# A change to a kernel

A Trainium2 kernel in Tile. Each change is traced through the code before it is run; then its result is given, and at the end why.

## The inputs

From the reference program:

~~~python
D_MODEL = 1024
BATCH = 1
SEQ = 1024
DEPTH = 2
DEC_BATCH = 8
DEC_SEQ = 1
PAST_LEN = 8192
PAGE_SIZE = 128
N_CONV_LAYERS = (DEPTH + 1) // 2
N_SSM_LAYERS = DEPTH // 2
CONV_WIDTH = 31
EXPAND = 2
D_INNER = EXPAND * D_MODEL
HEAD_DIM_SSM = 64
N_HEADS_SSM = D_INNER // HEAD_DIM_SSM
N_GROUPS_SSM = 8
HEADS_PER_GROUP = N_HEADS_SSM // N_GROUPS_SSM
D_STATE = 128
SSM_CONV_WIDTH = 4
SSM_CONV_DIM = D_INNER + 2 * N_GROUPS_SSM * D_STATE
SSM_IN_DIM = D_INNER + SSM_CONV_DIM + N_HEADS_SSM
CHUNK = 128
D_FF = ((8 * D_MODEL // 3 + 255) // 256) * 256
PLE_DIM = 256
EPS = 1e-6
kernel_name = "hybrid_conformer_mamba2_decode_step"
~~~

The reference program's inputs, by name, type and shape:

~~~text
x_prompt: float32 [1, 1024, 1024]
x_sample: float32 [8, 1, 1024]
p_prompt: float32 [2, 1, 1024, 256]
p_sample: float32 [2, 8, 1, 256]
state_conv_mixer: float32 [1, 8, 30, 1024]
state_ssm: float32 [1, 8, 32, 64, 128]
state_ssm_conv: float32 [1, 8, 3, 4096]
g_mix: float32 [2, 1024]
g_ffn: float32 [2, 1024]
g_ple: float32 [2, 1024]
g_final: float32 [1024]
cv_w_pw1: float32 [1, 1024, 2048]
cv_b_pw1: float32 [1, 2048]
cv_w_dw: float32 [1, 31, 1024]
cv_b_dw: float32 [1, 1024]
cv_ln_g: float32 [1, 1024]
cv_ln_b: float32 [1, 1024]
cv_w_pw2: float32 [1, 1024, 1024]
cv_b_pw2: float32 [1, 1024]
ssm_w_in: float32 [1, 1024, 6176]
ssm_w_conv: float32 [1, 4, 4096]
ssm_b_conv: float32 [1, 4096]
ssm_dt_bias: float32 [1, 32]
ssm_a_log: float32 [1, 32]
ssm_d: float32 [1, 32]
ssm_norm_g: float32 [1, 2048]
ssm_w_out: float32 [1, 2048, 1024]
ffn_w_gate: float32 [2, 1024, 2816]
ffn_w_up: float32 [2, 1024, 2816]
ffn_w_down: float32 [2, 2816, 1024]
ple_w_proj: float32 [2, 256, 1024]
ple_w_gate: float32 [2, 1024, 1024]
~~~

## The kernel

This version passes the check below. Parts that the changes do not touch are left out, as marked.

~~~python
from contextlib import ExitStack
from itertools import chain
import concourse.bass as bass
import concourse.tile as tile
from concourse import mybir
from concourse._compat import with_exitstack
F32 = mybir.dt.float32
F32R = mybir.dt.float32r
AF = mybir.ActivationFunctionType
ALU = mybir.AluOpType
AX = mybir.AxisListType
PSUM = bass.MemoryType.PSUM
DRAM = bass.MemoryType.DRAM
P = 128
D = 1024
KT = D // P
SEQ = 1024
NS = 8
T = SEQ + NS
DFF = 2816
CW = 31
NH = 32
# ... lines 23 to 28 stand in the diff
NF = DFF // P
FF_CHUNKS = (4, 4, 4, 4, 3, 3)
EPS = 1e-6
TAPPED = ()
SCALED_LATER = (0, 1, 2)
FILL = (2, 4, 4)
BANDS = (1, 2, 3)
WEB = 6
LOWG = ()
BANDED = tuple(m for m in range(KT) if m not in TAPPED)
VEC = {}
def _vec(name, n):
    VEC[name] = (sum(v[1] for v in VEC.values()), n)
for _name, _n in (("g_mix", 16), ("g_ffn", 16), ("g_ple", 16), ("g_final", 8), ("b_pw1", 16),
                  ("b_dw", 8), ("ln_g", 8), ("ln_b", 8), ("b_pw2", 8),
# ... lines 44 to 47 left out
def trunk_kernel(ctx: ExitStack, tc: tile.TileContext, I, O):
    nc = tc.nc
    V, S, G, TE = nc.vector, nc.scalar, nc.gpsimd, nc.tensor
    const = ctx.enter_context(tc.tile_pool(name="const", bufs=1))
    wp = ctx.enter_context(tc.tile_pool(name="wp", bufs=2))
    up = ctx.enter_context(tc.tile_pool(name="up", bufs=1, side="right"))
    dram = ctx.enter_context(tc.tile_pool(name="scr", bufs=1, space=DRAM))
    proj_d = [dram.tile([KT, P, T], F32, name=f"proj{i}") for i in range(2)]
    h_d = [dram.tile([KT, P, T], F32, name=f"h_d{i}") for i in range(2)]
    hid_d = [[dram.tile([P, T], F32, name=f"hid{i}_{f}") for f in range(NF)] for i in range(2)]
    r_d = dram.tile([KT, P, T], F32, name="r_d")
    y_d = [dram.tile([P, SEQ], F32, name=f"y_d{k}") for k in range(16)]
    ac_d = dram.tile([256 * P], F32, name="ac_d")
    bc_d = [dram.tile([NS * 256], F32, name=f"bc_d{g}") for g in range(NG)]
    vec = const.tile([P, NVEC], F32, name="vec")
    ident = const.tile([P, P], F32, name="ident")
    umask = const.tile([P, P], F32, name="umask")
    far = const.tile([P, P], F32, name="far")
    lraw = const.tile([P, P], F32, name="lraw")
    ones = const.tile([P, P], F32, name="ones")
    mean = const.tile([P, P], F32, name="mean")
    eps = const.tile([P, 1], F32, name="eps")
    V.memset(ones, 1.0)
    V.memset(mean, 1.0 / D)
# ... lines 72 to 77 stand in the diff
        nc.sync.dma_start(out=ident, in_=I["ident"])
        nc.sync.dma_start(out=umask, in_=I["umask"])
        nc.sync.dma_start(out=lraw, in_=I["lmask"])
        S.activation(out=far, in_=lraw, func=AF.Copy, scale=1e30)
    def col(name, i, n=1):
        o = VEC[name][0] + i
        return vec[:, o:o + n]
    def phases(t):
        v = t.rearrange("p (o c) -> p o c", c=PH)
        return v[:, :, :P], v[:, :, P]
    def as32(t):
        return t.bitcast(F32)
    def split(raw, hi, lo, scale=None, eng=V):
        if scale is None:
            S.activation(out=hi, in_=raw, func=AF.Copy)
            eng.tensor_tensor(out=lo, in0=raw, in1=as32(hi), op=ALU.subtract)
        else:
            S.activation(out=hi, in_=raw, func=AF.Copy, scale=scale)
            V.scalar_tensor_tensor(out=lo, in0=raw, scalar=scale, in1=as32(hi), op0=ALU.mult, op1=ALU.subtract)
    def slab(src, n, extra=None, bufs=2):
        raw = wp.tile([P, 1024], F32, name="wraw", tag="wraw")
        if extra is None:
            hi = wp.tile([P, 1024], F32R, name="whi", tag="whi")
            lo = wp.tile([P, 1024], F32R, name="wlo", tag="wlo")
        else:
            hi = extra.tile([P, 1024], F32R, name="xhi", tag="xhi", bufs=bufs)
            lo = extra.tile([P, 1024], F32R, name="xlo", tag="xlo", bufs=bufs)
        nc.sync.dma_start(out=raw[:, :n], in_=src)
        split(raw[:, :n], hi[:, :n], lo[:, :n])
        return hi[:, :n], lo[:, :n]
# ... lines 108 to 111 left out
    def product(out, w, m, xs, o, n):
        wh, wl = w
        k = len(xs)
        for i, (xh, xl) in enumerate(xs):
            mm3(out, wh[:, i, m:m + P], wl[:, i, m:m + P], xh[:, o:o + n], xl[:, o:o + n], i == 0, i == k - 1)
    def kview(w, k):
        return tuple(a.rearrange("p (k m) -> p k m", k=k) for a in w)
    queue = []
    def later(k, fn):
        queue.append([k, fn])
# ... lines 122 to 129 left out
    def behind(ins, *others):
        for x in others:
            tc.add_manual_dep(ins.ins, x.ins.name,
                              mybir.DependencyInfo(mybir.DependencyClass.NoSync, mybir.DependencyReason.DATA))
        return ins
    npool = []
    stats = []
    def open_norms(pool):
        npool[:] = [pool]
        stats[:] = [pool.tile([P, T], F32, name=f"stat{i}") for i in range(3)]
    class Norm:
        def __init__(self, ps):
            self.ps = ps
            self.acc = stats[0]
            stats[1], stats[2] = stats[2], stats[1]
            self.rstd = stats[1]
            self.seen = set()
            self.tail = None
        def add(self, x, o, n, eng=G, square=None):
            if square is not None:
                if o not in self.seen:
                    self.seen.add(o)
                    return square.tensor_tensor(out=self.acc[:, o:o + n], in0=x, in1=x, op=ALU.mult)
                sq = npool[0].tile([P, 384], F32, name="sq", tag="sq", bufs=2)
                square.tensor_tensor(out=sq[:, :n], in0=x, in1=x, op=ALU.mult)
            elif o not in self.seen:
                self.seen.add(o)
                return S.activation(out=self.acc[:, o:o + n], in_=x, func=AF.Square)
            else:
                sq = npool[0].tile([P, 384], F32, name="sq", tag="sq", bufs=2)
                self.squared = S.activation(out=sq[:, :n], in_=x, func=AF.Square)
            return eng.tensor_tensor(out=self.acc[:, o:o + n], in0=self.acc[:, o:o + n], in1=sq[:, :n], op=ALU.add)
        def add_last(self, x, n):
            sq = npool[0].tile([P, 384], F32, name="sq", tag="sq", bufs=2)
            S.activation(out=sq[:, :n], in_=x, func=AF.Square)
            self.tail = sq[:, :n]
        def finish(self, o, n):
            st = self.ps.tile([P, 512], F32, name="st", tag="st", bufs=1)
            TE.matmul(st[:, :n], lhsT=mean, rhs=self.acc[:, o:o + n], start=True, stop=self.tail is None)
            if self.tail is not None:
                TE.matmul(st[:, :n], lhsT=mean, rhs=self.tail, start=False, stop=True)
                self.tail = None
            r = self.rstd[:, o:o + n]
            root = S.activation(out=r, in_=st[:, :n], func=AF.Sqrt, bias=eps)
            return root, V.reciprocal(out=r, in_=r)
    def utile(k, dtype=F32R):
        return up.tile([P, T], dtype, name="u", tag="ua" if k < 4 else "ub", bufs=KT)
    U = [(utile(k), utile(k)) for k in range(KT)]
    def scaled_split(x, g, rstd, u, o, n, eng=V):
        uh, ul = u
        t = npool[0].tile([P, 384], F32, name="un", tag="un", bufs=2)
        V.scalar_tensor_tensor(out=t[:, :n], in0=x[:, o:o + n], scalar=g, in1=rstd[:, o:o + n],
                               op0=ALU.mult, op1=ALU.mult)
        split(t[:, :n], uh[:, o:o + n], ul[:, o:o + n], eng=eng)
    def ple_load(i, pt, stage, blocks=BLK, ks=(0, 1)):
        for o, n in blocks:
            for k in ks:
                raw = stage(k, o, n)
                nc.sync.dma_start(out=raw, in_=I["p"][i, k, :, o:o + n])
                split(raw, pt[k][0][:, o:o + n], pt[k][1][:, o:o + n])
    def ple_products(pool, ps, i, pt, tag, halves=(0, 1), w=None):
        for s in halves:
            w = w or kview(slab(I["w_proj"][i, s], 1024), 2)
            for mm in range(4):
                m = 4 * s + mm
                stg = pool.tile([P, T], F32, name="pstg", tag=tag, bufs=3 if tag == "v" else 2)
                for o, n in BLK:
                    a = ps.tile([P, 512], F32, name="a", tag="mm")
                    product(a[:, :n], w, mm * P, pt, o, n)
                    S.activation(out=stg[:, o:o + n], in_=a[:, :n], func=AF.Copy)
                nc.scalar.dma_start(out=proj_d[i][m], in_=stg)
                yield
            w = None
    OPS = ("B11", "B21", "T2", "T1", "T3", "T4", "B22")
    class Entry:
        def __init__(self, i, ps, xe):
            self.i, self.ps, self.xe = i, ps, xe
            self.rest = ExitStack()
            self.np = self.rest.enter_context(tc.tile_pool(name=f"fn{i}", bufs=1, side="right", reuse_waits="tile"))
            hb = self.rest.enter_context(tc.tile_pool(name=f"fb{i}", bufs=1, side="right", reuse_waits="tile"))
            self.tp = self.rest.enter_context(tc.tile_pool(name=f"ft{i}", bufs=1, side="right", reuse_waits="tile"))
            self.first = ExitStack()
            ha = self.first.enter_context(tc.tile_pool(name=f"fa{i}", bufs=1, side="right", reuse_waits="tile"))
            self.h = [[p.tile([P, HT], F32, name=f"h{x}{m}") for m in range(KT)] for x, p in (("b", hb), ("a", ha))][::-1]
            self.rstd = [None, None]
            self.acc = [None, None]
            self.X = [{}, {}]
        def add(self, j, m, b):
            i = self.i
            o = QT * b
            x = self.h[j][m][:, o:o + QT]
# ... lines 221 to 234 stand in the diff
                TE.matmul(st[:, :QT], lhsT=mean, rhs=self.acc[j][:, o:o + QT], start=True, stop=True)
                r = self.rstd[j][:, o:o + QT]
                S.activation(out=r, in_=st[:, :QT], func=AF.Sqrt, bias=eps)
                V.reciprocal(out=r, in_=r)
        def slot(self, j, op, x):
            if j == 0 and op != "T4":
                return self.xe.tile([P, T], F32R, name=f"x{op}{x}", tag="xe", bufs=12)
            if j == 0:
                tag = "ua"
            else:
                tag = "ua" if op in ("B11", "B21", "T2") else "ub"
            return up.tile([P, T], F32R, name=f"x{op}{x}", tag=tag, bufs=KT)
        def prepare(self, j):
            i, h, r = self.i, self.h[j], self.rstd[j]
            def scaled(name, k0):
                t = self.tp.tile([P, 4, HT], F32, name=name)
                for k in range(4):
                    V.scalar_tensor_tensor(out=t[:, k], in0=h[k0 + k], scalar=col("g_ffn", 8 * i + k0 + k), in1=r,
                                           op0=ALU.mult, op1=ALU.mult)
                return t[:, :, :QT], t[:, :, QT:]
            def operand(op, src):
                hi, lo = (self.slot(j, op, x).rearrange("p (k t) -> p k t", k=4) for x in "hl")
                split(src, hi, lo)
                self.X[j][op] = hi, lo
            b11, b12 = scaled("b1", 0)
            operand("B11", b11)
            b21, b22 = scaled("b2", 4)
            operand("B21", b21)
            V.tensor_tensor(out=b11, in0=b12, in1=b11, op=ALU.subtract)
            t2 = self.tp.tile([P, 4, QT], F32, name="t2")
            V.tensor_tensor(out=t2, in0=b22, in1=b11, op=ALU.subtract)
            operand("T2", t2)
            operand("T1", b11)
            V.tensor_tensor(out=b12, in0=b22, in1=b12, op=ALU.subtract)
            operand("T3", b12)
            V.tensor_tensor(out=b21, in0=b21, in1=t2, op=ALU.subtract)
            operand("T4", b21)
            operand("B22", b22)
    STEPS7 = (("A", "A11", "B11"), ("B", "A12", "B21"), ("A", "S2", "T2"), ("C", "S1", "T1"),
              ("A", "S3", "T3"), ("A", "A22", "T4"), ("C", "S4", "B22"))
    def gate_up(i, entry, ps):
        with ExitStack() as stack:
            def sub(name):
                return stack.enter_context(tc.tile_pool(name=f"{name}{i}", bufs=1, reuse_waits="tile"))
            def weights(f, pool):
                rg = wp.tile([P, 1024], F32, name="wraw", tag="wraw")
                ru = wp.tile([P, 1024], F32, name="wraw", tag="wraw")
                nc.sync.dma_start(out=rg, in_=I["w_gate"][i, f])
                nc.sync.dma_start(out=ru, in_=I["w_up"][i, f])
                W = {}
                def put(names, src, p, tag):
                    n = 512 * len(names)
                    hi, lo = (p.tile([P, n], F32R, name=f"{tag}{x}", tag=f"{tag}{x}") for x in "hl")
                    split(src, hi, lo)
                    for q, name in enumerate(names):
                        W[name] = tuple(t[:, 512 * q:512 * q + 512].rearrange("p (k m) -> p k m", k=4) for t in (hi, lo))
                hi, lo = wp.tile([P, 1024], F32R, name="whi", tag="whi"), wp.tile([P, 1024], F32R, name="wlo", tag="wlo")
                split(rg, hi, lo)
                for q, name in enumerate(("A11", "A12")):
                    W[name] = tuple(t[:, 512 * q:512 * q + 512].rearrange("p (k m) -> p k m", k=4) for t in (hi, lo))
# ... lines 295 to 298 left out
                V.tensor_tensor(out=s2, in0=s1, in1=rg[:, :512], op=ALU.subtract)
                put(("S2", "S1"), sa, pool, "wa")
                V.tensor_tensor(out=s3, in0=rg[:, :512], in1=ru[:, :512], op=ALU.subtract)
                V.tensor_tensor(out=s4, in0=rg[:, 512:], in1=s2, op=ALU.subtract)
# ... lines 303 to 305 left out
            def units(us):
                state = [dict() for _ in us]
                for bank_, a, x in STEPS7:
                    for (f, j, W), d in zip(us, state):
                        if bank_ not in d:
                            d[bank_] = ps.tile([P, 512], F32, name=f"p{bank_}", tag="mm")[:, :QT]
# ... lines 312 to 316 left out
                        xh, xl = entry.X[j][x]
# ... lines 318 to 321 left out
            def evict(f, j, d, a):
                pool = small[j % len(small)]
                def e(name):
                    return pool.tile([P, QT], F32, name=name)
# ... lines 326 to 328 left out
                elif a == "A12":
                    s = d["s1"] = e("s1")
                    V.tensor_tensor(out=s, in0=d["B"], in1=d["p1"], op=ALU.add)
                    S.activation(out=s, in_=s, func=AF.Silu)
# ... lines 333 to 339 left out
                elif a == "A22":
                    d["hid"] = pool.tile([P, HT], F32, name="hid")
                    V.tensor_tensor(out=d["hid"][:, :QT], in0=d["A"], in1=d["s1"], op=ALU.mult)
                elif a == "S4":
                    s = d["u2"]
                    V.tensor_tensor(out=s, in0=d["C"], in1=s, op=ALU.add)
                    S.activation(out=s, in_=s, func=AF.Silu)
                    V.tensor_tensor(out=d["hid"][:, QT:], in0=s, in1=d["u3"], op=ALU.mult)
                    nc.sync.dma_start(out=hid_d[i][f][:, HT * j:HT * j + HT], in_=d["hid"])
# ... lines 349 to 351 left out
            entry.finish(1)
            entry.prepare(1)
            units([(0, 0, W)])
            units([(0, 1, W)])
            entry.rest.close()
            pools.append(sub("gb"))
            small.append(sub("gf"))
# ... lines 359 to 361 left out
    def ffn(i, entry, ps, xs):
        gate_up(i, entry, ps)
        xs.close()
        hs = ExitStack()
        open_norms(hs.enter_context(tc.tile_pool(name=f"np{i}f", bufs=1, side="right", reuse_waits="tile")))
        hpool = hs.enter_context(tc.tile_pool(name=f"hp{i}f", bufs=1, side="right", reuse_waits="tile"))
        h = [hpool.tile([P, T], F32, name=f"h{m}") for m in range(KT)]
        with tc.tile_pool(name=f"ffn{i}", bufs=2, reuse_waits="tile") as pool:
            starts = [sum(FF_CHUNKS[:c]) for c in range(len(FF_CHUNKS))]
            last = len(FF_CHUNKS) - 1
            def hidden(c):
                out = []
                for f in range(starts[c], starts[c] + FF_CHUNKS[c]):
                    raw = pool.tile([P, T], F32, name="hraw", tag="hraw")
                    nc.sync.dma_start(out=raw, in_=hid_d[i][f])
                    hl = [pool.tile([P, T], F32R, name="hh", tag="hh", bufs=6) if c == last else
                          up.tile([P, T], F32R, name="hh", tag="ub" if c % 2 else "ua", bufs=KT) for _ in "hl"]
                    split(raw, *hl)
                    out.append(tuple(hl))
                return out
            def down(c, s, extra=None):
                k = FF_CHUNKS[c]
                o0 = starts[c] * P * D + s * P * k * 256
                src = I["w_down"][i, o0:o0 + P * k * 256].rearrange("(p x) -> p x", p=P)
                return kview(slab(src, k * 256, extra), k)
            def add_down(w, mm, m, hid, o, n):
                a = ps.tile([P, 512], F32, name="a", tag="mm")
                product(a[:, :n], w, mm * P, hid, o, n)
# ... lines 390 to 392 left out
            for m in range(KT):
                nc.sync.dma_start(out=h[m], in_=h_d[i][m])
            for c in range(last):
                for s in range(4):
                    w = down(c, s)
                    for mm in range(2):
                        for o, n in BLK:
                            add_down(w, mm, 2 * s + mm, hid, o, n)
# ... lines 401 to 404 left out
            with tc.tile_pool(name=f"ffx{i}", bufs=2, reuse_waits="tile") as xp:
                norm = Norm(ps)
                ws = []
                for o, n in BLK:
                    for m in range(KT):
                        if o == 0 and m % 2 == 0:
                            ws.append(down(last, m // 2, xp if m >= 4 else None))
                        add_down(ws[m // 2], m % 2, m, hid, o, n)
                        norm.add(h[m][:, o:o + n], o, n)
                        split(h[m][:, o:o + n], u[m][0][:, o:o + n], u[m][1][:, o:o + n],
                              scale=col("g_ple", 8 * i + m))
                    later(4, lambda o=o, n=n: norm.finish(o, n))
        return h, hs, u, norm.rstd
    def grouped(xp, weight, emit, after, cut=4):
        for ms in (range(cut), range(cut, KT)):
            ws = {}
            for o, n in BLK:
                for m in ms:
                    if o == 0:
                        ws[m] = kview(slab(weight(m), 1024, xp if m - ms[0] >= 2 else None, len(ms) - 2), KT)
                    emit(m, ws[m], o, n)
# ... lines 426 to 428 left out
    def ple(i, h, nu, rstd2, ps, after):
        with tc.tile_pool(name=f"pleg{i}", bufs=2, reuse_waits="tile") as pool:
            norm = Norm(ps)
            def emit(m, w, o, n):
                pj = pool.tile([P, 384], F32, name="pj", tag="pj", bufs=3)
                nc.sync.dma_start(out=pj[:, :n], in_=proj_d[i][m, :, o:o + n])
                a = ps.tile([P, 512], F32, name="a", tag="mm")
                product(a[:, :n], w, 0, nu, o, n)
# ... lines 437 to 441 left out
                if o != BLK[-1][0] or m < KT - 1:
                    norm.add(h[m][:, o:o + n], o, n, V)
                else:
                    behind(S.activation(out=warm[:, :1], in_=warm[:, 1:], func=AF.Sqrt), x, norm.squared)
                    norm.add_last(h[m][:, o:o + n], n)
            def done(o, n):
                def run():
                    norm.finish(o, n)
                    after(norm.rstd, o, n)
                later(1, run)
            grouped(pool, lambda m: I["w_pgate"][i, m], emit, done, 2)
    l1a = None
    ps0 = ExitStack()
    ps = ps0.enter_context(tc.tile_pool(name="ps0", bufs=7, space=PSUM, reuse_waits="tile"))
    hp = ExitStack()
    open_norms(hp.enter_context(tc.tile_pool(name="np0", bufs=1, side="right", reuse_waits="tile")))
    hpool = hp.enter_context(tc.tile_pool(name="hp0", bufs=1, side="right", reuse_waits="tile"))
    h = [hpool.tile([P, T], F32, name=f"h{m}") for m in range(KT)]
    with tc.tile_pool(name="l0", bufs=2, reuse_waits="tile") as pool:
        norm = Norm(ps)
        def load_x(o, n):
            for m in range(KT):
                nc.sync.dma_start(out=h[m][:, o:o + n], in_=I["x"][m, :, o:o + n])
# ... lines 465 to 467 left out
        def ready(b):
            o, n = BLK[b]
            for m in range(KT):
                if b in SCALED_LATER:
                    split(h[m][:, o:o + n], U[m][0][:, o:o + n], U[m][1][:, o:o + n], scale=col("g_mix", m))
                else:
                    scaled_split(h[m], col("g_mix", m), norm.rstd, U[m], o, n)
        def pw1_weights(m):
            return [kview(slab(I["w_pw1"][i], 1024), KT) for i in (m, m + KT)]
        with tc.tile_pool(name="ple0", bufs=2, reuse_waits="tile") as pp:
            pt = [(pp.tile([P, T], F32R, name="ph", tag="ph"), pp.tile([P, T], F32R, name="pl", tag="pl"))
                  for _ in range(2)]
            praw = [pp.tile([P, T], F32, name="praw", tag="praw") for _ in range(2)]
            w0 = [wp.tile([P, 1024], F32, name="wraw", tag="wraw")] + \
                [pp.tile([P, 1024], F32R, name=f"w{x}", bufs=1) for x in "hl"]
            for k in range(2):
                hf = slice(512 * k, 512 * k + 512)
                nc.sync.dma_start(out=w0[0][:, hf], in_=I["w_proj"][0, 0, :, hf])
                split(*(t[:, hf] for t in w0))
                ple_load(0, pt, lambda k, o, n: praw[k][:, o:o + n], BLK[:1], (k,))
            ple_load(0, pt, lambda k, o, n: praw[k][:, o:o + n], BLK[1:])
            nc.sync.dma_start(out=vec, in_=I["vec"])
            load_x(*BLK[0])
            w1 = pw1_weights(0)
            for b in BLK[1:]:
                load_x(*b)
            for _ in ple_products(pp, ps, 0, pt, "pstg", (0,), kview(w0[1:], 2)):
                pass
            squares(*BLK[0])
            if 0 not in SCALED_LATER:
                norm.finish(*BLK[0])
            ready(0)
        cs = pool.tile([P, T], F32, name="cs", tag="cs", bufs=1)
# ... lines 501 to 504 left out
        with tc.tile_pool(name="conv", bufs=2, reuse_waits="tile") as cp:
            def pw1(m, out, w=None):
                wa, wg = w or pw1_weights(m)
                v = cp.tile([P, T], F32, name="v", tag="v", bufs=3)
                out.append(v)
                for i, (o, n) in enumerate(BLK):
                    a = ps.tile([P, 512], F32, name="a", tag="mm")
                    product(a[:, :n], wa, 0, U, o, n)
                    b = ps.tile([P, 512], F32, name="b", tag="mm")
                    product(b[:, :n], wg, 0, U, o, n)
                    if i in SCALED_LATER:
                        r = norm.rstd[:, o:o + n]
# ... lines 517 to 523 left out
                    S.activation(out=g[:, :n], in_=s[:, :n], func=AF.Sigmoid, bias=col("b_pw1", KT + m))
                    V.scalar_tensor_tensor(out=v[:, o:o + n], in0=t[:, :n], scalar=col("b_pw1", m), in1=g[:, :n],
                                           op0=ALU.add, op1=ALU.mult)
                    yield
                S.activation(out=st[:, m, :, CW - 1], in_=phases(v)[1], func=AF.Copy)
            def conv(m, v):
                vo = phases(v)[0]
                V.tensor_copy(out=vlast[:, m].rearrange("p (b o) -> p o b", o=8), in_=vo[:, :, P - 4:P])
                c = h[m]
                cv, c8 = phases(c)
                taps(m, vo, cv)
                if m not in TAPPED:
                    bands(m, c)
                pr = cp.tile([P, NS, CW], F32, name="pr", tag="pr", bufs=1)
                wv = col("w_dw", CW * m, CW).unsqueeze(1).broadcast_to([P, NS, CW])
                V.tensor_tensor(out=pr, in0=st[:, m], in1=wv, op=ALU.mult)
                V.tensor_reduce(out=c8, in_=pr, axis=AX.X, op=ALU.add)
                V.tensor_scalar(out=c8, in0=c8, scalar1=col("b_dw", m), scalar2=None, op0=ALU.add)
# ... lines 542 to 548 stand in the diff
            def taps(m, vo, cv):
                S.activation(out=cv, in_=vo, func=AF.Identity, scale=col("w_dw", CW * m + CW - 1), bias=col("b_dw", m))
                for d in range(1, CW):
                    e, f = divmod(d, 8)
                    w = col("w_dw", CW * m + CW - 1 - d)
                    parts = []
                    if e not in BANDS or m in TAPPED:
                        parts.append((cv[:, f:, e:], vo[:, :8 - f, :P - e]))
                    if f and (e + 1 not in BANDS or m in TAPPED):
                        parts.append((cv[:, :f, e + 1:], vo[:, 8 - f:, :P - e - 1]))
                    for dst, src in parts:
                        V.scalar_tensor_tensor(out=dst, in0=src, scalar=w, in1=dst, op0=ALU.mult, op1=ALU.add)
            def load_raw(m, v):
                vo = phases(v)[0]
                raw = cp.tile([P, 8, P + 4], F32, name="craw", tag="craw")
                G.memset(raw[:, :, 0:4], 0.0)
                craw[m] = raw, [nc.sync.dma_start(out=raw[:, g, 4:], in_=vo[16 * g:16 * g + 16]) for g in range(8)]
            craw = {}
            def bands(m, c):
                raw = craw[m][0]
                nb = len(BANDS)
                hb = cp.tile([P, 64 * nb], F32, name="hb", tag="hb")
                nc.sync.dma_start(out=hb, in_=I["w_band"][m])
                back = cp.tile([P, 8, P], F32, name="back", tag="back")
                for q in range(2):
                    acc = ps.tile([P, 4, P], F32, name="cacc", tag="mm")
                    for j in range(4):
                        g = 4 * q + j
                        we = cp.tile([P, nb, P], F32, name="we", tag="we", bufs=WEB)
                        hv = hb[:, 8 * nb * g:8 * nb * (g + 1)].rearrange("p (e o) -> p e o", e=nb)
                        V.tensor_tensor(out=we.rearrange("p e (c o) -> p e c o", o=8), in0=cm,
                                        in1=hv.unsqueeze(2).broadcast_to([P, nb, 16, 8]), op=ALU.mult)
                        for i, e in enumerate(BANDS):
                            TE.matmul(acc[:, j], lhsT=we[:, i], rhs=raw[:, g, 4 - e:132 - e],
                                      start=i == 0, stop=i == nb - 1)
                    co = cp.tile([P, 4, P], F32, name="co", tag="co")
                    S.activation(out=co, in_=acc, func=AF.Copy)
                    for j in range(4):
                        g = 4 * q + j
                        x = nc.sync.dma_start(out=back[16 * g:16 * g + 16], in_=co[:, j])
# ... lines 589 to 594 stand in the diff
                norm.finish(*BLK[0])
            for b in (1, 2):
                squares(*BLK[b])
                if b in SCALED_LATER:
                    ready(b)
                    next(it)
                    norm.finish(*BLK[b])
                else:
                    next(it)
                    norm.finish(*BLK[b])
                    ready(b)
            nc.sync.dma_start(out=st, in_=I["conv_state"])
            nc.sync.dma_start(out=cmask, in_=I["cmask"])
            for _ in it:
                pass
            load_consts()
            load_raw(0, vs[0])
            for m in range(KT):
                if m + 1 < KT:
                    for _ in pw1(m + 1, vs):
                        pass
                    load_raw(m + 1, vs[m + 1])
                if m == KT - 1:
                    for i in (1, 0):
# ... lines 619 to 704 stand in the diff
        for m in range(KT):
            scaled_split(h[m], col("g_mix", 8 + m), rstd, U[m], o, n, LO[BLK.index((o, n))][m])
            nc.sync.dma_start(out=r_d[m, :, o:o + n], in_=h[m][:, o:o + n])
    l1 = ExitStack()
    pa = l1.enter_context(tc.tile_pool(name="l1a", bufs=1, reuse_waits="tile"))
    def new_raw():
        raw = pa.tile([P, 3 + T], F32, name="raw", tag="raw", bufs=2)
        G.memset(raw[:, 0:3], 0.0)
        return raw
    raws = [new_raw(), new_raw()]
    cst = pa.tile([P, 32, NS, 4], F32, name="cst")
    ncp = pa.tile([P, 32, 3], F32, name="ncp")
    xs_all = pa.tile([P, 32, NS], F32, name="xs_all")
    zs_all = pa.tile([P, 16, NS], F32, name="zs_all")
# ... lines 719 to 722 left out
    nc.sync.dma_start(out=cst, in_=I["ssm_conv_state"])
    nc.sync.dma_start(out=rows, in_=I["rows"])
    def bank(tag, bufs=1):
        return ps.tile([P, 512], F32, name=tag, tag=tag, bufs=bufs)
# ... lines 727 to 741 left out
    def in_proj(w, dst, sample, func, off=0):
        for o, n in BLKP:
            a = bank("mm", mm_bufs[0])
            product(a[:, :n], w, 0, U, o, n)
            by_token(dst[:, off:off + T], a, o, n, func)
            if o == BLKP[-1][0]:
                G.tensor_copy(out=sample, in_=dst[:, off + SEQ:off + T])
            tick()
            yield
    def win(i):
        return kview(slab(I["w_in"][i], 1024), KT)
    ple(0, h, U, rstd, ps, after0)
    its = [in_proj(win(16 + ct), raw, cst[:, ct, :, 3], AF.Copy, 3) for ct, raw in zip((16, 24), raws)]
    for it in its:
        for _ in range(2):
            next(it)
    flush()
    for it in its:
        for _ in it:
            pass
    ps0.close()
    hp.close()
    with tc.tile_pool(name="ps1", bufs=1, space=PSUM, reuse_waits="tile") as ps, \
            tc.tile_pool(name="l1b", bufs=2, reuse_waits="tile") as pool:
# ... lines 766 to 773 left out
        for tag, shape, n in (("bf", [512], 3), ("cf", [512], 3), ("btok", [512], 3), ("ztok", [4, 256], 4),
# ... lines 775 to 777 left out
                              ("zf", [T], 1)):
            pool.tile([P] + shape, F32, name="order", tag=tag, bufs=n)
        def decays():
# ... lines 781 to 785 left out
            ab, e, w1, ln, a_t = v9(t1, 0), v9(t1, 1), v9(t1, 2), v9(t2, 0), v9(t2, 1)
# ... lines 787 to 790 left out
            nc.sync.dma_start(out=wr, in_=I["w_dt"])
            nc.sync.dma_start(out=e2, in_=I["e2"])
            nc.sync.dma_start(out=t3[:NH, P:2 * P], in_=I["m32"])
            split(wr, wh, wl)
            dT = pool.tile([P, T], F32, name="dTt", tag="zf", bufs=1)
            for o, n in BLKP:
                pdt = bank("mm", 3)
                for k in range(KT):
                    wk = slice(k * NH, (k + 1) * NH)
                    mm3(pdt[:NH, :n], wh[:, wk], wl[:, wk], U[k][0][:, o:o + n], U[k][1][:, o:o + n],
# ... lines 801 to 812 left out
            S.activation(out=e, in_=ab, func=AF.Exp, scale=-1.0)
            V.tensor_scalar(out=w1, in0=e, scalar1=1.0, scalar2=None, op0=ALU.add)
            S.activation(out=ln, in_=w1, func=AF.Ln)
            V.tensor_scalar(out=ab, in0=w1, scalar1=-1.0, scalar2=None, op0=ALU.add)
            V.tensor_tensor(out=e, in0=e, in1=ab, op=ALU.subtract)
            V.reciprocal(out=w1, in_=w1)
            V.tensor_tensor(out=e, in0=e, in1=w1, op=ALU.mult)
            V.tensor_tensor(out=ln, in0=ln, in1=e, op=ALU.add)
            V.scalar_tensor_tensor(out=dt, in0=dt, scalar=0.0, in1=ln, op0=ALU.max, op1=ALU.add)
# ... lines 822 to 825 left out
            for lhs, dst in ((umask, ea), (lraw, dtd), (ones, cd)):
# ... lines 827 to 829 left out
                if dst is ea:
                    S.activation(out=nac.rearrange("p c h -> p (c h)"), in_=b[:, :256], func=AF.Copy, scale=-1.0)
# ... lines 832 to 851 left out
        def xbc_tile(ct, w, raw=None):
            if raw is None:
                raw = new_raw()
                for _ in in_proj(w, raw, cst[:, ct, :, 3], AF.Copy, 3):
                    pass
            G.tensor_copy(out=ncp[:, ct], in_=raw[:, SEQ:SEQ + 3])
            tag = "xf" if ct < 16 else ("bf" if ct < 24 else "cf")
            out = []
            for hf in range(2):
                d = pool.tile([P, 512], F32, name=tag, tag=tag, bufs=2 if ct < 16 else 3)
                o = 512 * hf
                S.activation(out=d, in_=raw[:, 3 + o:515 + o], func=AF.Identity, scale=col("w_conv", 4 * ct + 3),
                             bias=col("b_conv", ct))
                for j in (2, 1, 0):
                    V.scalar_tensor_tensor(out=d, in0=raw[:, j + o:j + o + 512], scalar=col("w_conv", 4 * ct + j),
                                           in1=d, op0=ALU.mult, op1=ALU.add)
                S.activation(out=d, in_=d, func=AF.Silu)
                out.append(d)
            pr = pool.tile([P, NS, 4], F32, name="spr", tag="spr")
            V.tensor_tensor(out=pr, in0=cst[:, ct],
                            in1=col("w_conv", 4 * ct, 4).unsqueeze(1).broadcast_to([P, NS, 4]), op=ALU.mult)
            s8 = pool.tile([P, NS], F32, name="s8", tag="s8")
            V.tensor_reduce(out=s8, in_=pr, axis=AX.X, op=ALU.add)
            S.activation(out=xs_all[:, ct], in_=s8, func=AF.Silu, bias=col("b_conv", ct))
            return out
        def z_tile(zt, w):
            z = pool.tile([P, T], F32, name="zf", tag="zf", bufs=1)
            for _ in in_proj(w, z, zs_all[:, zt], AF.Silu):
# ... lines 880 to 889 left out
        grp = [dict() for _ in range(NG)]
        def xbc_group(g):
            d = grp[g]
            def b_():
                d["bf"] = bf = xbc_tile(16 + g, *(weights() if g else (None, raws[0])))
                d["btok"] = []
                for hf in range(2):
                    t = pool.tile([P, 4, P], F32, name="btok", tag="btok", bufs=3)
                    later(2, lambda hf=hf, t=t: to_tokens(bf[hf], t, 0))
                    d["btok"].append(t)
# ... lines 900 to 1027 left out
        def sample_norm(g0, g1):
# ... lines 1029 to 1037 left out
            def finish():
                b = bank("cb")
                TE.matmul(b[:, :8 * n], lhsT=ones, rhs=t2.rearrange("p a b -> p (a b)"), start=True, stop=True)
                S.activation(out=r, in_=b[:, :8 * n].rearrange("p (a b) -> p a b", a=n), func=AF.Copy)
                r2 = r.rearrange("p (a i) b -> p a i b", i=2)
                q = t2[:, :n // 2]
                V.tensor_tensor(out=q, in0=r2[:, :, 0], in1=r2[:, :, 1], op=ALU.add)
                S.activation(out=q, in_=q, func=AF.Sqrt, bias=eps, scale=1.0 / 256)
                V.reciprocal(out=q, in_=q)
                V.tensor_tensor(out=t.rearrange("p (a i) b -> p a i b", i=2),
                                in0=t.rearrange("p (a i) b -> p a i b", i=2),
                                in1=q.unsqueeze(2).broadcast_to([P, n // 2, 2, NS]), op=ALU.mult)
                V.tensor_tensor(out=ysm[:, sl], in0=t, in1=hb(col("norm_g", 2 * g0, n), n, NS), op=ALU.mult)
# ... lines 1051 to 1128 left out
    with tc.tile_pool(name="ps2", bufs=7, space=PSUM, reuse_waits="tile") as ps:
        mm_bufs[0] = 7
        xs = ExitStack()
        xe = xs.enter_context(tc.tile_pool(name="xe1", bufs=1, side="right", reuse_waits="tile"))
        C = [tuple(xe.tile([P, T], F32R, name="c", tag="xe", bufs=12) for _ in "hl") for k in range(4)]
        for _ in w_out(2, load_y(2, C, staging, ysm)):
            pass
        ys = load_y(3, U[:4], staging, ysm)
        entry = Entry(1, ps, xe)
# ... lines 1138 to 1154 left out
        h, hp, u, rstd = ffn(1, entry, ps, xs)
        out = ctx.enter_context(tc.tile_pool(name="out", bufs=1)).tile([P, KT, BLK[-1][1]], F32, name="out")
        def after1(rstd, o, n):
            for m in range(KT):
                hx, g, r = h[m][:, o:o + n], col("g_final", m), rstd[:, o:o + n]
# ... lines 1160 to 1213 left out
    a["w_pw2"] = mtiles(f["cv_w_pw2"][0])
# ... lines 1215 to 1253 left out
def kernel(**inputs):
# ... lines 1255 to 1260 left out
    arrays, I, O = {}, {}, {}
    for name, a in _layout(inputs).items():
        arrays[f"in_{name}"] = a
        I[name] = nc.dram_tensor(f"in_{name}", a.shape, _mybir.dt.from_np(a.dtype), kind="ExternalInput").ap()
    for name, shape in _OUT_SHAPES.items():
        O[name] = nc.dram_tensor(f"out_{name}", shape, _mybir.dt.from_np(np.dtype("float32")), kind="ExternalOutput").ap()
# ... lines 1267 to 1281 left out
~~~

## The check

Each version is built for the chip and then run in the instruction-level simulator with its race detector on. The run must end, and the outputs must be finite and agree with the reference within bounds. A version can fail by a data race, a semaphore race, a deadlock, NaN or inf, wrong values, a read of memory that it has not written, or a refusal by the build. The simulator fills memory that was never written with NaN and refuses most reads of bytes that still belong to an earlier tile. Tile gives a tile its slot at its first write; tiles of one tag take their slots in the order in which the code first writes them, while other ready work may be reordered; a deadlock over slots is found when the kernel is built.

## Change 1, to the kernel above

~~~diff
--- before.py
+++ after.py
@@ -23,6 +23,7 @@
 NG = 8
 PH = SEQ // 8 + 1
 BLK = ((0, 344), (344, 344), (688, 344))
+BLQ = tuple((T // 4 * b, T // 4) for b in range(4))
 BLKP = ((0, 388), (388, 386), (774, 258))
 HT = T // 2
 QT = T // 4
@@ -72,6 +73,7 @@
     V.memset(eps, EPS)
     warm = const.tile([P, 2], F32, name="warm")
     V.memset(warm, 1.0)
+    acc0 = const.tile([P, HT], F32, name="acc0")
     half = const.tile([P, 4], F32, name="half")
     V.memset(half, -0.5)
     def load_consts():
@@ -221,14 +223,17 @@
             nc.sync.dma_start(out=h_d[i][m, :, HT * j + o:HT * j + o + QT], in_=x)
             if self.acc[j] is None:
                 self.acc[j] = self.np.tile([P, HT], F32, name="acc", tag="acc")
-                self.rstd[j] = self.np.tile([P, HT], F32, name="rstd", tag="rstd", bufs=2)
+            self.square(self.acc[j][:, o:o + QT], x, m, self.np)
+        @staticmethod
+        def square(acc, x, m, pool):
             if m == 0:
-                S.activation(out=self.acc[j][:, o:o + QT], in_=x, func=AF.Square)
+                S.activation(out=acc, in_=x, func=AF.Square)
                 return
-            sq = self.np.tile([P, QT], F32, name="sq", tag="sq", bufs=2)
+            sq = pool.tile([P, QT], F32, name="sq", tag="sq", bufs=2)
             S.activation(out=sq, in_=x, func=AF.Square)
-            G.tensor_tensor(out=self.acc[j][:, o:o + QT], in0=self.acc[j][:, o:o + QT], in1=sq, op=ALU.add)
+            G.tensor_tensor(out=acc, in0=acc, in1=sq, op=ALU.add)
         def finish(self, j):
+            self.rstd[j] = self.np.tile([P, HT], F32, name="rstd", tag="rstd", bufs=2)
             for b in range(2):
                 o = QT * b
                 st = self.ps.tile([P, 512], F32, name="st", tag="st", bufs=1)
@@ -542,7 +547,7 @@
                 if m == 0:
                     S.activation(out=cs, in_=c, func=AF.Copy)
                 elif m == KT - 1:
-                    for o, n in BLK:
+                    for o, n in BLQ:
                         V.tensor_tensor(out=cs[:, o:o + n], in0=cs[:, o:o + n], in1=c[:, o:o + n], op=ALU.add)
                 else:
                     V.tensor_tensor(out=cs, in0=cs, in1=c, op=ALU.add)
@@ -589,6 +594,11 @@
                         if m == KT - 2 and q == 1:
                             behind(x, *craw[KT - 1][1])
                 V.tensor_tensor(out=phases(c)[0], in0=phases(c)[0], in1=back, op=ALU.add)
+            class Lent:
+                pool = cp
+                def tile(self, *args, **kw):
+                    return self.pool.tile(*args, **kw)
+            lent = Lent()
             vs = []
             it = pw1(0, vs, w1)
             if 0 in SCALED_LATER:
@@ -619,86 +629,94 @@
                         praw = [utile(0, F32) for _ in range(2)]
                         ple_load(i, U[4 + 2 * i:6 + 2 * i], lambda k, o, n: praw[k][:, o:o + n])
                     U[:4] = [(utile(0), utile(0)) for _ in range(4)]
-                    it = chain(ple_products(cp, ps, 1, U[6:], "v"), ple_products(cp, ps, 0, U[4:6], "v", (1,)))
+                    it = chain(ple_products(lent, ps, 1, U[6:], "v"), ple_products(lent, ps, 0, U[4:6], "v", (1,)))
                     for _ in range(FILL[0]):
                         next(it)
                 conv(m, vs[m])
             nc.sync.dma_start(out=O["conv_p"], in_=vlast)
             nc.sync.dma_start(out=O["conv_s"], in_=st)
+        with tc.tile_pool(name="lnw", bufs=1, reuse_waits="tile") as lp:
+            lent.pool = lp
             ln = Norm(ps)
             for _ in range(FILL[1]):
                 next(it)
-            mus = []
-            for o, n in BLK:
+            def center(b):
+                o, n = BLQ[b]
                 mu = ps.tile([P, 512], F32, name="mu", tag="mm")
                 TE.matmul(mu[:, :n], lhsT=mean, rhs=cs[:, o:o + n], start=True, stop=True)
-                mus.append(mu)
-            def center(b, m):
-                o, n = BLK[b]
-                cx = h[m][:, o:o + n]
-                return V.tensor_tensor(out=cx, in0=cx, in1=mus[b][:, :n], op=ALU.subtract)
-            def square(b, m):
-                o, n = BLK[b]
-                return ln.add(h[m][:, o:o + n], o, n, V if b == 0 else G, None if b == 0 else G)
-            def finish(b, root_behind=(), recip_behind=()):
-                root, recip = ln.finish(*BLK[b])
-                behind(root, *root_behind)
-                behind(recip, *recip_behind)
+                for m in range(KT):
+                    cx = h[m][:, o:o + n]
+                    V.tensor_tensor(out=cx, in0=cx, in1=mu[:, :n], op=ALU.subtract)
+                    ln.add(cx, o, n, G)
+            def finish(b):
+                root, recip = ln.finish(*BLQ[b])
                 behind(S.activation(out=warm[:, :1], in_=warm[:, 1:], func=AF.Silu), root)
-                return root, recip
-            def apply(b, m):
-                o, n = BLK[b]
-                t = npool[0].tile([P, 384], F32, name="un", tag="un", bufs=2)
-                x = V.tensor_tensor(out=t[:, :n], in0=h[m][:, o:o + n], in1=ln.rstd[:, o:o + n], op=ALU.mult)
-                s = pool.tile([P, 384], F32, name="s", tag="s")
-                y = S.activation(out=s[:, :n], in_=t[:, :n], func=AF.Silu, bias=col("ln_b", m), scale=col("ln_g", m))
-                V.tensor_copy(out=U[m][0][:, o:o + n], in_=s[:, :n])
-                z = V.tensor_tensor(out=U[m][1][:, o:o + n], in0=s[:, :n], in1=as32(U[m][0][:, o:o + n]), op=ALU.subtract)
-                return x, y, z
-            for m in range(KT):
-                center(0, m)
-                x = square(0, m)
-            for m in range(4):
-                behind(center(1, m), x)
-                square(1, m)
-            for _ in range(FILL[2]):
+            def apply(b):
+                o, n = BLQ[b]
+                for m in range(KT):
+                    t = lp.tile([P, QT], F32, name="lt", tag="lt", bufs=4)
+                    V.tensor_tensor(out=t, in0=h[m][:, o:o + n], in1=ln.rstd[:, o:o + n], op=ALU.mult)
+                    S.activation(out=t, in_=t, func=AF.Silu, bias=col("ln_b", m), scale=col("ln_g", m))
+                    split(t, U[m][0][:, o:o + n], U[m][1][:, o:o + n])
+            def pw2_first(m, w, b):
+                o, n = BLQ[b]
+                x = lp.tile([P, QT], F32, name="rx", tag="rx", bufs=4)
+                nc.sync.dma_start(out=x, in_=I["x"][m, :, o:o + n])
+                a = ps.tile([P, 512], F32, name="a", tag="mm")
+                product(a[:, :n], w, 0, U, o, n)
+                V.scalar_tensor_tensor(out=x, in0=a[:, :n], scalar=col("b_pw2", m), in1=x, op0=ALU.add, op1=ALU.add)
+                nc.sync.dma_start(out=h_d[0][m, :, o:o + n], in_=x)
+                Entry.square(acc0[:, o:o + n], x, m, lp)
+            def pw2_weights(m, extra):
+                return kview(slab(I["w_pw2"][m], 1024, lp if extra else None, 4), KT)
+            center(0)
+            for _ in range(2):
                 next(it)
-            root, recip = finish(0)
+            ws = [pw2_weights(m, False) for m in range(2)]
+            center(1)
+            finish(0)
             for _ in it:
                 pass
-            for m in range(KT):
-                x, y, z = apply(0, m)
-            for m in range(4, KT):
-                behind(center(1, m), recip)
-                square(1, m)
-            for m in range(KT):
-                behind(center(2, m), x)
-                square(2, m)
-            for b in (1, 2):
-                finish(b, (y,), (z,))
-                for m in range(KT):
-                    x, y, z = apply(b, m)
+            apply(0)
+            for m in range(6):
+                if m >= 2:
+                    ws.append(pw2_weights(m, True))
+                pw2_first(m, ws[m], 0)
+            finish(1)
+            apply(1)
+            center(2)
+            for m in range(6):
+                pw2_first(m, ws[m], 1)
+            finish(2)
+            center(3)
+            apply(2)
+            finish(3)
+            for m in (6, 7):
+                w = pw2_weights(m, False)
+                for b in range(2):
+                    pw2_first(m, w, b)
+            apply(3)
     hp.close()
     xs = ExitStack()
     entry = Entry(0, ps, xs.enter_context(tc.tile_pool(name="xe0", bufs=1, reuse_waits="tile")))
-    for j in range(2):
+    entry.acc[0] = acc0
+    for m in range(KT):
+        nc.sync.dma_start(out=entry.h[0][m], in_=h_d[0][m, :, :HT])
+    for m in range(KT):
+        nc.sync.dma_start(out=entry.h[1][m], in_=I["x"][m, :, HT:])
+    for m in range(KT):
+        w = kview(slab(I["w_pw2"][m], 1024), KT)
         for b in range(2):
-            for m in range(KT):
-                o = QT * b
-                nc.sync.dma_start(out=entry.h[j][m][:, o:o + QT], in_=I["x"][m, :, HT * j + o:HT * j + o + QT])
-        for m in range(KT):
-            w = kview(slab(I["w_pw2"][m], 1024), KT)
-            for b in range(2):
-                o = QT * b
-                a = ps.tile([P, 512], F32, name="a", tag="mm")
-                product(a[:, :QT], w, 0, U, HT * j + o, QT)
-                hx = entry.h[j][m][:, o:o + QT]
-                V.scalar_tensor_tensor(out=hx, in0=a[:, :QT], scalar=col("b_pw2", m), in1=hx, op0=ALU.add, op1=ALU.add)
-                entry.add(j, m, b)
-            if j == 1 and m == 1:
-                entry.finish(0)
-                entry.prepare(0)
-                entry.first.close()
+            o = QT * b
+            a = ps.tile([P, 512], F32, name="a", tag="mm")
+            product(a[:, :QT], w, 0, U, HT + o, QT)
+            hx = entry.h[1][m][:, o:o + QT]
+            V.scalar_tensor_tensor(out=hx, in0=a[:, :QT], scalar=col("b_pw2", m), in1=hx, op0=ALU.add, op1=ALU.add)
+            entry.add(1, m, b)
+        if m == 1:
+            entry.finish(0)
+            entry.prepare(0)
+            entry.first.close()
     h, hp, U, rstd = ffn(0, entry, ps, xs)
     LO = ((V, G) * 4,) * 3
     def after0(rstd, o, n):
~~~

### Trace

1. The hunks in order.
   - `BLQ`: four token blocks of T // 4.
   - `acc0`: a const tile [P, HT], 516 × 4 = 2064 bytes a partition.
   - `Entry.add`: squaring moves into the static `square(acc, x, m, pool)`; the `rstd` tile moves into `finish`.
   - `conv`: the last `cs` add runs over `BLQ`.
   - `Lent`: forwards `tile` to `cp`, later to `lp`; both `ple_products` generators draw tag "v" through it.
   - Layer norm: `cp` closes first, pool `lnw` opens; new `center`, `finish`, `apply`, `pw2_first`, `pw2_weights`; tags "lt", "rx", "sq", "xhi", "xlo" in `lp`, "whi"/"wlo"/"wraw" in `wp`, "mm"/"st" in PSUM, and tiles of `U`.
   - Entry 0: `h[0]` is loaded back from `h_d[0]`, and only the second half runs pw2 in the entry loop.

2. Block arithmetic. T = 1024 + 8 = 1032, so T // 4 = 258 and `BLQ` is (0,258), (258,258), (516,258), (774,258), ending at 1032. HT = 516, so blocks 0 and 1 cover exactly `acc0` and the first half. The `sq` tile of 384 in `Norm.add` holds 258 columns, and one matmul output of 258 fp32 is 1032 bytes, inside one 2 KiB bank. The `cs` adds cover every column once. Closed by the numbers.

3. Does `Entry.square` seed `acc0`? `pw2_first(m, ws[m], 0)` starts at m = 0, where `S.activation(out=acc, in_=x, func=AF.Square)` writes columns 0:258. The same happens for b = 1 on 258:516. For m = 1..5, then 6 and 7, `G.tensor_tensor` adds SBUF operands only, legal for GpSimd. `entry.acc[0] = acc0` precedes `entry.finish(0)`, and all 8 m are included. The `rstd` tile is now created in `finish`, before the Sqrt writes it. No unwritten byte is read here.

4. Does the generator keep a tile of the closed `cp`? Each trip evaluates `pool.tile(...)` anew, `nc.scalar.dma_start(out=proj_d[i][m], in_=stg)` precedes the `yield`, and `lent.pool = lp` is set before the next `next(it)`. The two trips of `FILL[0]` used `cp` and are complete in code. With tag "v" the call asks for bufs=3 in either pool. That suspicion closes on the per-trip lookup.

5. Next, the weight slots. `slab` with `extra=None` takes `whi` and `wlo` from `wp`, whose pool has bufs=2. The chain is `ple_products(lent, ps, 1, U[6:], "v")` with halves (0, 1), four yields each, then `ple_products(lent, ps, 0, U[4:6], "v", (1,))` with four yields: 12 in all. Trips taken:
   - `FILL[0]` = 2: slab A (i=1, s=0), m = 0, 1.
   - `FILL[1]` = 4: m = 2, 3 on A, then slab B (i=1, s=1), m = 4, 5.
   - after `center(0)`, 2 more: m = 6, 7 on B. Total 8; the generator stands at its eighth yield.
   
   The i = 0 generator has not started; its `slab(I["w_proj"][0, 1], 1024)` runs only on the ninth `next`.

6. Then comes `ws = [pw2_weights(m, False) for m in range(2)]`. `extra` is None, so these are two slabs in `wp`: W0 follows A's slot, W1 follows B's. A and B have only the products already issued as readers, so W0 and W1 obtain their slots. Both slots of `whi` and of `wlo` now belong to W0 and W1.

7. Next `for _ in it: pass` takes trips 9 to 12. Trip 9 creates slab C for i=0, s=1, again `whi`/`wlo` from `wp`. Its first write must follow those of W0 and W1, as tiles of one tag are first written in code order. With two slots, C needs the slot of W0 or of W1 to be released. Who reads W0? `pw2_first(0, ws[0], 0)`, and later `pw2_first(0, ws[0], 1)`; the release depends on all of them. Can those run without C?

8. `pw2_first` calls `product(a[:, :n], w, 0, U, o, n)`. `kview(..., KT)` and `len(xs)` = 8, so the product reads all of `U[0..7]` at columns 0:258, including `U[4]` and `U[5]`. These columns are written by `apply(0)` through `split(t, U[m][0][:, o:o + n], U[m][1][:, o:o + n])`.

9. Could `U[4]` be a fresh tile there, free of the ple operands? `U[:4] = [(utile(0), utile(0)) for _ in range(4)]` replaces only the first four pairs. The slice `U[4:6]` given to the i = 0 generator holds the same tile tuples as `U[4]`, `U[5]`. `ple_load(i, U[4 + 2 * i:6 + 2 * i], ...)` with i = 0 fills them with the p data. No printed line between there and `apply(0)` rebinds them.

10. The products of C read `pt` over `BLK`; the first block is 0:344, which overlaps 0:258. They precede `apply(0)` in code, so the writes of `apply(0)` into `U[4]` and `U[5]` must wait for C's reads; a write before them would replace the operand.

11. The ring is therefore: C's split waits for the slot of W0 or of W1; W0's release waits for `pw2_first(0, ws[0], 0)` and W1's for `pw2_first(1, ws[1], 0)`; those products wait for `apply(0)` at m = 4, 5; that write waits for C's products; those wait for C's split. Reordering does not help, since every link is a data or slot dependency. Could C land in another pool? `slab(I["w_proj"][i, s], 1024)` passes no `extra`, so no. Could W0 be released at block 0 alone? Even its first reader lies behind `apply(0)`, so an earlier release of that kind changes nothing.

12. The old order had `for _ in it: pass` before any pw2 slab; W0 and W1 did not exist yet, so C simply followed A and B.

13. Remaining places. `pw2_weights(m, True)` for m = 2..5 asks for four `xhi`/`xlo` with bufs=4: four tiles in four slots. For m = 6, 7 `wp` would follow W1, after its block-1 reads, and C. `h_d[0]` columns 0:516 are written for all m by `pw2_first` before the reload in code, on a tracked DRAM tile. The `mu` tiles share "mm" and are read by VectorE only, one PSUM input each. The SBUF total with `lnw` open cannot be formed, because left-out lines hold sizes of other pools.

14. Weighing: the value paths hold up, while the slot ring of steps 7 to 11 has no schedule that avoids it, and such a ring is found when the kernel is built. The forecast is a deadlock on the `whi`/`wlo` slots of `wp`.

Verdict before the run: it deadlocks (chance of passing: 4 in 100).

### Result

The version deadlocked.

~~~text
DeadlockException: Deadlock detected!
Tile rx_3312 (needed by I-3313, InstDMACopy from kernel.py::664) is waiting for a slot of tag 'rx' (without tag= or offset=, a tile's tag is its name) of pool 'lnw' (bufs=4); all of that tag's slots are held by rx_3168, rx_3198, rx_3236, rx_3274.
Tile whi_3019 (needed by I-3022, InstActivation from kernel.py::94) is waiting for a slot of tag 'whi' (without tag= or offset=, a tile's tag is its name) of pool 'wp' (bufs=2); all of that tag's slots are held by whi_2970, whi_2976.
Tile lt_3417 (needed by I-3418, InstTensorTensor from kernel.py::658) is waiting for a slot of tag 'lt' (without tag= or offset=, a tile's tag is its name) of pool 'lnw' (bufs=4); all of that tag's slots are held by lt_3148, lt_3153, lt_3407, lt_3412.
Tile wraw_3801 (needed by I-3804, InstDMACopy from kernel.py::107) is waiting for a slot of tag 'wraw' (without tag= or offset=, a tile's tag is its name) of pool 'wp' (bufs=2); all of that tag's slots are held by wraw_3018, wraw_3731.
If the tiles on a line above must be live at the same time, raise bufs= for their tag or give some of them another tag.
  line 1285, in kernel: with _tile.TileContext(nc, schedule_with_timeline_sim=True) as tc:
~~~

## Trying a fix

Steps 5 to 11 found this fault: whi_3019 is slab C, refused because whi_2970 and whi_2976, W0 and W1, hold both slots of `whi` in `wp`. The rx, lt and wraw lines likely follow from it. C must precede the pw2 slabs; moving them costs no space.

~~~diff
--- before.py
+++ after.py
@@ -673,9 +673,9 @@
             for _ in range(2):
                 next(it)
-            ws = [pw2_weights(m, False) for m in range(2)]
             center(1)
             finish(0)
             for _ in it:
                 pass
+            ws = [pw2_weights(m, False) for m in range(2)]
             apply(0)
             for m in range(6):
~~~

Slab C now takes the slot of A, whose products come earlier; W0 and W1 then follow B and C. Every later slab in `wp` follows readers that stand before it in code, as do the four `rx` and four `lt` slots. No tile is added. What remains is a fault that the build stopped short of, in values or races; the printed lines show none, so passing is likely. Chance of passing: 86 in 100.

The patched version passed the check.

The pass confirms that moving the `ws` line was enough, and that no second fault that the check can find stood behind the ring; the patched version was not run on a chip. The patch cures the fault. It gives up placing the first two pw2 slabs ahead of the drain in the code, an order that the change may have chosen for overlap. The rest of change 1 stands; its hunks passed together, and none was tested alone. The printed code shows no other place to mend.

## Why change 1 failed

The rule that decides the case comes from the message and the stated check: a tile needs a free slot of its tag, and tiles of one tag are first written in code order. The tiles that hold all the slots of a tag must therefore not all depend, for their release, on the readers of a later tile of that tag.

In the kernel before change 1 no pw2 slab existed before the drain, so no ple slab waited for a slab whose products read what the layer norm writes into `U` after the drain.

On a chip. The build stops while the instructions are being ordered, so no program exists and nothing reaches a chip.

The trace in hindsight. The verdict was right. Steps 5 to 11 decided it, and they hold: the message names a `whi` tile that waits at an activation with both slots held, as step 11 said. The deadlock by itself tests neither the values of steps 2 and 3 nor the `xhi`/`xlo` count of step 13. The patched version passed with that code unchanged, which bears them out. Step 13 could not form the space sum from the printed lines, and the same pass shows that the tiles fit. No second fault appeared.

To carry over. When weight loads are hoisted above the draining of a generator that takes slabs from the same tag, count which slabs the generator has yet to create and how many slots the hoisted tiles leave for them. If they leave none, check whether any reader of each hoisted tile depends on overwriting operands that those later slabs' products still read.
